# A change to a kernel

A Trainium2 kernel in Tile. Each change is traced through the code before it is run; then its result is given, and at the end why.

## The inputs

From the reference program:

~~~python
D_MODEL = 1024
BATCH = 1
SEQ = 512
DEPTH = 2
CTX_LEN = 256
GRID_W = 64
HEAD_DIM = 64
ATTN_HEADS = 8
ATTN_KV_HEADS = 2
ATTN_GROUP = ATTN_HEADS // ATTN_KV_HEADS
WINDOW = 128
ATTN_BLOCK = 128
RET_HEADS = 8
RET_DK = 64
RET_DV = 64
RET_CHUNK = 128
FOURIER_GROUPS = 4
FOURIER_DIM = 128
ATTN_WIDTH = ATTN_HEADS * HEAD_DIM
KV_WIDTH = ATTN_KV_HEADS * HEAD_DIM
RET_QK_WIDTH = RET_HEADS * RET_DK
RET_WIDTH = RET_HEADS * RET_DV
FOURIER_WIDTH = FOURIER_GROUPS * FOURIER_DIM
N_BRANCH = 3
IN_WIDTHS = (ATTN_WIDTH, KV_WIDTH, KV_WIDTH, RET_QK_WIDTH, RET_QK_WIDTH, RET_WIDTH, RET_WIDTH, FOURIER_WIDTH, N_BRANCH * D_MODEL)
IN_COLS = sum(IN_WIDTHS)
N_GROUPS = 4
EXPERTS_PER_GROUP = 8
N_EXPERTS = N_GROUPS * EXPERTS_PER_GROUP
TOP_K = 2
EXPERT_HIDDEN = 512
MOE_BLOCK = 128
ROPE_BASE = 10000.0
NORM_EPS = 1e-6
GN_EPS = 1e-5
kernel_name = "hybrid_flow_backbone"
F32 = jnp.float32
_drawn_inputs = setup_inputs
def setup_inputs(seed: int = 0) -> dict:
    key = jax.random.key(seed)
    ks = jax.random.split(key, 24)
    D = D_MODEL
    nrm = lambda k, shape, s: jax.random.normal(k, shape, F32) * s
    base_logit = jnp.asarray(np.log(2.0 ** (5 + np.arange(RET_HEADS)) - 1.0).astype(np.float32))
    return {
        'x': nrm(ks[0], (BATCH, SEQ, D), 1.0),
        'c': nrm(ks[1], (BATCH, D), 1.0),
        'ctx': nrm(ks[2], (BATCH, CTX_LEN, D), 1.0),
        'c_ctx': nrm(ks[3], (D,), 1.0),
        'norm_mix': 1.0 + nrm(ks[4], (DEPTH, D), 0.05),
        'norm_ffn': 1.0 + nrm(ks[5], (DEPTH, D), 0.05),
        'w_ada': nrm(ks[6], (DEPTH, D, 6 * D), 0.5 * D ** -0.5),
        'b_ada': nrm(ks[7], (DEPTH, 6 * D), 0.02),
        'w_in': nrm(ks[8], (DEPTH, D, IN_COLS), D ** -0.5),
        'attn_sink': nrm(ks[9], (DEPTH, ATTN_HEADS), 0.5),
        'ret_decay_fwd': base_logit[None, :] + nrm(ks[10], (DEPTH, RET_HEADS), 0.1),
        'ret_decay_bwd': base_logit[None, :] + nrm(ks[11], (DEPTH, RET_HEADS), 0.1),
        'w_branch_attn': nrm(ks[12], (DEPTH, ATTN_WIDTH, D), ATTN_WIDTH ** -0.5),
        'w_branch_fourier': nrm(ks[13], (DEPTH, FOURIER_WIDTH, D), FOURIER_WIDTH ** -0.5),
        'w_branch_ret': nrm(ks[14], (DEPTH, RET_WIDTH, D), RET_WIDTH ** -0.5),
        'w_out': nrm(ks[15], (DEPTH, D, D), D ** -0.5),
        'w_router_group': nrm(ks[16], (DEPTH, D, N_GROUPS), D ** -0.5),
        'b_router_group': nrm(ks[17], (DEPTH, N_GROUPS), 0.01),
        'w_router_expert': nrm(ks[18], (DEPTH, D, N_EXPERTS), D ** -0.5),
        'b_router_expert': nrm(ks[19], (DEPTH, N_EXPERTS), 0.01),
        'w_exp_gate': nrm(ks[20], (DEPTH, N_EXPERTS, D, EXPERT_HIDDEN), D ** -0.5),
        'w_exp_up': nrm(ks[21], (DEPTH, N_EXPERTS, D, EXPERT_HIDDEN), D ** -0.5),
        'w_exp_down': nrm(ks[22], (DEPTH, N_EXPERTS, EXPERT_HIDDEN, D), EXPERT_HIDDEN ** -0.5),
        'norm_final': 1.0 + nrm(ks[23], (D,), 0.05),
    }
def setup_inputs(seed=0):
    import zlib
    import numpy as np
    out = dict(_drawn_inputs(seed))
    spreads = {}
    factors = {'attn_sink': 25.303, 'b_router_group': 35.15, 'b_router_expert': 6.661}
    for name, (base, spread) in spreads.items():
        noise = np.random.default_rng([zlib.crc32(name.encode()), seed]).standard_normal(out[name].shape)
        drawn = base * np.exp(spread * noise) if base else spread * noise
        out[name] = __import__('jax').numpy.asarray(drawn.astype(out[name].dtype))
    for name, factor in factors.items():
        out[name] = (out[name] * factor).astype(out[name].dtype)
    return out
~~~

## The kernel

This version passes the check below. Parts that the changes do not touch are left out, as marked.

~~~python
import math
from contextlib import ExitStack
import numpy as np
import concourse.bass as bass
import concourse.tile as tile
from concourse import mybir
from concourse._compat import with_exitstack
F32 = mybir.dt.float32
R32 = mybir.dt.float32r
I32 = mybir.dt.int32
U32 = mybir.dt.uint32
AF = mybir.ActivationFunctionType
OP = mybir.AluOpType
AX = mybir.AxisListType
ET = mybir.EngineType
PSUM = bass.MemoryType.PSUM
DRAM = bass.MemoryType.DRAM
D = 1024
NT = 6
SYNC = mybir.DependencyInfo(mybir.DependencyClass.Sync, mybir.DependencyReason.DATA)
T = 768
NE = 32
NEG = -1.0e30
BIG = 4194304.0
NSL = (1, 2)
SLOTS = ([4, 6, 5, 4, 4, 4] + [3] * 6 + [2] * 16 + [1] * 4, [3] * 2 + [4] * 4 + [3] * 3 + [2] * 8 + [1] * 15)
T1_CA, T1_SA, T1_CR, T1_SR = 0, 512, 1024, 1536
T1_KA, T1_VA, T1_CEN = 0, 768, 1536
M_5, M_2, M_MID = 0, 128, 640
T2_LAT, T2_CTX, T2_CF, T2_ALT, T2_ALTC, T2_ROW, T2_ROWC, T2_N = 0, 1024, 1280, 1536, 1540, 1542, 1799, 1928
CP, _o = {}, 0
for _k, _n in (("ident", 128), ("tri", 128), ("iota1", 64), ("iota0", 32), ("i64", 16), ("kcon", 96), ("tok2", 6),
               ("hbm2", 2), ("zc", 2), ("bo", 2)):
    CP[_k] = (_o, _o + _n)
    _o += _n
T3_E1, T3_E2, T3_XF, T3_XB = 0, 128, 256, 384
def bcast_rows(ap_row, n, p=128):
    return bass.AP(tensor=ap_row.tensor, offset=ap_row.offset, ap=[[0, p], [1, n]])
def bmid(ap, n):
    return ap.unsqueeze(1).broadcast_to([ap.shape[0], n, ap.shape[1]])
def blast(ap, n):
    k = len(ap.shape)
    return ap.unsqueeze(k).broadcast_to(list(ap.shape) + [n])
@with_exitstack
def tile_backbone(ctx: ExitStack, tc: tile.TileContext, a: dict, out: bass.AP, stop=None, dbg=None):
    nc = tc.nc
    PE, ACT, DVE, POOL, SP = nc.tensor, nc.scalar, nc.vector, nc.gpsimd, nc.sync
    big = ctx.enter_context(tc.tile_pool(name="big", bufs=20))
    raws = ctx.enter_context(tc.tile_pool(name="raws", bufs=4))
    hls = ctx.enter_context(tc.tile_pool(name="hls", bufs=3))
    w2 = ctx.enter_context(tc.tile_pool(name="w2", bufs=7))
    cst = ctx.enter_context(tc.tile_pool(name="cst", bufs=1))
    sm = ctx.enter_context(tc.tile_pool(name="sm", bufs=2))
    psmm = ctx.enter_context(tc.tile_pool(name="psmm", bufs=3, space=PSUM))
    pssc = ctx.enter_context(tc.tile_pool(name="pssc", bufs=2, space=PSUM))
    pstr = ctx.enter_context(tc.tile_pool(name="pstr", bufs=2, space=PSUM))
    psov = ctx.enter_context(tc.tile_pool(name="psov", bufs=1, space=PSUM))
    drp = ctx.enter_context(tc.tile_pool(name="drp", bufs=1, space=DRAM))
    cnt = [0]
    def nm(s):
        cnt[0] += 1
        return f"{s}_{cnt[0]}"
    def unit(name, dtype=F32, n=2048):
        return big.tile([128, n], dtype, name=nm(name), tag="c8")
    def W2(name, n=512, dtype=F32):
        return w2.tile([128, n], dtype, name=nm(name), tag="w2")
    def ps(pool, tag):
        return pool.tile([128, 512], F32, name=nm(tag), tag=tag)
    def psm():
        return ps(psmm, "mm")
    def pss():
        return ps(pssc, "sc")
    def pst():
        return ps(pstr, "tr")
    def pso():
        return ps(psov, "ov")
    def small(n, name, dtype=F32, bufs=2):
        return sm.tile([128, n], dtype, name=nm(name), tag=name, bufs=bufs)
    def const(n, name, src=None, dtype=F32):
        t = cst.tile([128, n], dtype, name=name)
        if src is not None:
            SP.dma_start(t, src)
        return t
    mod_d = drp.tile([2, 2, 6144], F32, name="mod_d")
    h2_d = [drp.tile([2 * n, 512], F32, name=f"h2_d{n}") for n in (768, 512)]
    y_d = [drp.tile([4 * n, 512], F32, name=f"y_d{n}") for n in (768, 512)]
    x_d = drp.tile([512, 1024], F32, name="x_d")
# ... lines 88 to 92 left out
    ACT.dma_start(cp, a["cp"])
    for i, src in enumerate((a["x"][0:256, :], a["x"][256:512, :], a["ctx"])):
        ACT.dma_start(xin[i].rearrange("p (t c) -> p t c", t=2), src.rearrange("(t p) c -> p t c", p=128))
    ident, tri, iota1, iota0, i64 = (cp[:, CP[k][0]:CP[k][1]] for k in ("ident", "tri", "iota1", "iota0", "i64"))
    tok2, hbm2, zc, bo = (cp[:, CP[k][0]:CP[k][1]] for k in ("tok2", "hbm2", "zc", "bo"))
    kcon = cp[:, CP["kcon"][0]:CP["kcon"][1]].rearrange("p (k e) -> p k e", k=3)
    cs = cst.tile([128, 8 * 32], F32, name="cs", tag="V_")
# ... lines 100 to 107 left out
    def rsqrt(dst, src, n):
        POOL.tensor_tensor(dst, src, mhalf[:, 0:n], op=OP.pow)
    def ada_part(l, q, kc, acc, start, stop):
        w = unit("wada")
        SP.dma_start(w, a["w_ada"][l, q, kc])
        for c in range(4):
            PE.matmul(acc[c * 32:c * 32 + 32, :], cs3[:, kc, :], w[:, c * 512:c * 512 + 512],
                      start=start, stop=stop, skip_group_check=True)
# ... lines 116 to 130 left out
    def ada_feature(l, row):
        a1 = const(16, f"a1_{l}")
        b1 = const(16, f"b1_{l}")
        t = pst()
        for s in range(4):
            PE.transpose(t[:, s * 128:s * 128 + 128], row[:, s * 128:s * 128 + 128], ident)
        tv = t.rearrange("p (s w h m) -> p s w h m", s=4, w=2, h=2)
        for st in range(2):
            for w, dst in ((0, b1), (1, a1)):
                dv = dst[:, st * 8:st * 8 + 8].rearrange("p (h s) -> p h s", h=2)
                DVE.tensor_copy(dv, tv[:, :, w, :, st].transpose([0, 2, 1]))
        ab[l] = (a1, b1)
    def ada_now(l, q):
        acc = pso()
        for kc in range(8):
            ada_part(l, q, kc, acc, kc == 0, kc == 7)
        row = cst.tile([128, 512], F32, name=nm("arow"), tag="arow")
        SP.dma_start(row, a["b_ada"][l, q])
        DVE.tensor_tensor(row, acc, row, op=OP.add)
        ada_finish(l, q, row)
    def ada_steps():
        for l, q in ((0, 1), (0, 2), (1, 0), (1, 1)):
            row = cst.tile([128, 512], F32, name=nm("arow"), tag="arow")
# ... lines 154 to 161 left out
        row = cst.tile([128, 512], F32, name=nm("arow"), tag="arow")
# ... lines 163 to 181 left out
    def ada_step():
        next(ada_it, None)
    def mod_bcast(dst, l, st, which):
        SP.dma_start(dst, bcast_rows(mod_d[l, st:st + 1, which * 1024:which * 1024 + 1024], 1024))
    def split_load(src):
        r = raws.tile([128, 512], F32, name=nm("raw"), tag="raw")
        SP.dma_start(r, src)
        hl = hls.tile([128, 2, 512], R32, name=nm("hl"), tag="hl")
        ACT.copy(hl[:, 0], r)
        DVE.tensor_tensor(hl[:, 1], r, hl[:, 0].bitcast(F32), op=OP.subtract)
        return hl
    def split_to(dh, dl, src):
        ACT.copy(dh, src)
        DVE.tensor_tensor(dl, src, dh.bitcast(F32), op=OP.subtract)
# ... lines 196 to 202 left out
        for seg, xt, n, st in (parts if l == 0 else parts[::-1]):
# ... lines 204 to 228 left out
    def proj_pieces(l, todo):
        halves = [(i, hh) for i in range(len(todo)) for hh in range(2)]
        def load(j):
            i, hh = halves[j]
            return split_load(a["w_in"][l, todo[i][0], hh]).rearrange("p w (k c) -> p w k c", k=4)
        w = load(0)
        for j, (i, hh) in enumerate(halves):
            segs, use = todo[i][1:]
            if hh == 0:
                res = [psm() for _ in segs]
            nxt = load(j + 1) if j + 1 < len(halves) else None
            parts = [(o, s, range(4)) for o, s in zip(res, segs)]
            if len(parts) == 1:
                parts = [(*parts[0][0:2], range(0, 2)), (*parts[0][0:2], range(2, 4))]
            for m, (o, (h, lo, n), ks) in enumerate(parts):
                for k in ks:
                    kc = hh * 4 + k
                    wh, wl = w[:, 0, k, :], w[:, 1, k, :]
                    PE.matmul(o[:, 0:n], wh, h[kc], start=kc == 0, stop=False)
                    PE.matmul(o[:, 0:n], wh, lo[kc], start=False, stop=False)
                    PE.matmul(o[:, 0:n], wl, h[kc], start=False, stop=kc == 7)
                if hh and m == len(parts) - 1:
                    use([o[:, 0:n] for o, (_, _, n) in zip(res, segs)])
                yield
            w = nxt
    SWAP = [(i + 16) % 32 for i in range(32)]
    def rot(dst, p, cos, sin):
        s = W2("shuf")
        DVE.tensor_tensor(dst, p, cos, op=OP.mult)
        DVE.stream_shuffle(s, p, SWAP)
        POOL.tensor_tensor(s, s, sin, op=OP.mult)
        POOL.tensor_tensor(dst, dst, s, op=OP.add)
    def to_tokens(dst, src, segs, by=None):
        for lo, n in segs:
            t = pst()
            for i in range(n):
                if by is None:
                    PE.transpose(t[:, i * 128:i * 128 + 128], src(lo + i), ident)
                else:
                    PE.matmul(t[:, i * 128:i * 128 + 128], src(lo + i), by, start=True, stop=True)
            ACT.copy(dst[:, lo:lo + n, :], t[:, 0:n * 128].rearrange("p (i c) -> p i c", i=n))
# ... lines 270 to 273 left out
        DVE.tensor_tensor(e, e, x, op=OP.max)
        ACT.activation(e, e, AF.Exp, scale=-1.0)
        DVE.tensor_scalar(z, e, 2.0, None, op0=OP.add)
        DVE.reciprocal(z, z)
        DVE.tensor_tensor(z, z, e, op=OP.mult)
        DVE.tensor_tensor(z2, z, z, op=OP.mult)
# ... lines 280 to 283 left out
        DVE.tensor_tensor(p, p, z, op=OP.mult)
        DVE.tensor_scalar(z, x, 0.0, None, op0=OP.min)
        DVE.scalar_tensor_tensor(dst, p, -2.0, z, op0=OP.mult, op1=OP.add)
    decay = {}
    def decay_logs(l):
        dec = small(16, "dec", bufs=1)
        SP.dma_start(dec, bcast_rows(a["dec"][l:l + 1], 16))
        lg = cst.tile([128, 16], F32, name=f"lg{l}", tag="lg")
        log_sigmoid(lg, dec, 16)
        decp = small(8, "decp", bufs=1)
        for hf in range(2):
            src = a["decp"][l, hf:hf + 1]
            SP.dma_start(decp[hf * 64:hf * 64 + 64, :],
                         bass.AP(tensor=src.tensor, offset=src.offset, ap=[[0, 64], [1, 8]]))
        lgp = cst.tile([128, 8], F32, name=f"lgp{l}", tag="lgp")
        log_sigmoid(lgp, decp, 8)
        g128 = cst.tile([128, 8], F32, name=f"g128{l}", tag="g128")
        ACT.activation(g128, lgp, AF.Exp, scale=128.0)
        Z = cst.tile([128, 16], F32, name=f"Z{l}", tag="Z")
        DVE.tensor_scalar(Z[:, 0:8], lg[:, 0:8], zc[:, 0:1], None, op0=OP.mult)
        DVE.tensor_scalar(Z[:, 8:16], lg[:, 8:16], zc[:, 1:2], None, op0=OP.mult)
        ACT.activation(Z, Z, AF.Exp)
        DVE.tensor_scalar(Z, Z, 0.125, None, op0=OP.mult)
        sink = cst.tile([128, 8], F32, name=f"sink{l}", tag="sink")
        SP.dma_start(sink, bcast_rows(a["sink"][l:l + 1], 8))
        nsink = cst.tile([128, 8], F32, name=f"nsink{l}", tag="nsink")
        DVE.tensor_scalar(nsink, sink, -1.0, None, op0=OP.mult)
        return lg, lgp, g128, Z, sink, nsink
    def decay_tables(lg, lgp):
        misc = unit("misc")
        t3 = W2("t3")
        SP.dma_start(t3, a["t3"])
        E1, E2 = t3[:, T3_E1:T3_E1 + 128], t3[:, T3_E2:T3_E2 + 128]
        Dt = misc[:, 0:1024].rearrange("p (h i) -> p h i", h=8)
        XI = misc[:, 1024:2048].rearrange("p (g d i) -> p g d i", g=4, d=2)
        for h in range(8):
            DVE.tensor_scalar(Dt[:, h, :], E1, lg[:, h:h + 1], None, op0=OP.mult)
            DVE.scalar_tensor_tensor(Dt[:, h, :], E2, lg[:, 8 + h:9 + h], Dt[:, h, :], op0=OP.mult, op1=OP.add)
        ACT.activation(misc[:, 0:1024], misc[:, 0:1024], AF.Exp)
        DVE.tensor_scalar(misc[:, 0:1024], misc[:, 0:1024], 0.125, None, op0=OP.mult)
        for p in range(4):
            for d in range(2):
                src = t3[:, T3_XF + d * 128:T3_XF + d * 128 + 128]
                ACT.activation(XI[:, p, d, :], src, AF.Exp, scale=lgp[:, p * 2 + d:p * 2 + d + 1])
        return Dt, XI
    def layer(l, xt_l, xt_c):
        full = l == 0
        NS = NSL[l]
        TL = [0, 1, 2, 3, 4, 5] if full else [2, 3, 4, 5]
        TN = len(TL) * 128
        lat, cx = make_h(l, xt_l, xt_c)
        both = [cx, lat]
# ... lines 336 to 340 left out
        CA, SA = rope[:, T1_CA:T1_CA + 512], rope[:, T1_SA:T1_SA + 512]
        CR, SR = rope[:, T1_CR:T1_CR + 512], rope[:, T1_SR:T1_SR + 512]
# ... lines 343 to 350 left out
        def o_tiles(b):
            oT[b] = [unit("oh" + b, R32), unit("ol" + b, R32)]
            if full:
                octx[b] = unit("oc" + b, R32)
        def o_ap(b, w, g, ctx_):
            if ctx_:
                return octx[b][:, (w * 4 + g) * 256:(w * 4 + g) * 256 + 256]
            return oT[b][w][:, g * 512:g * 512 + 512]
# ... lines 359 to 385 left out
        def ret_chain(p, st):
# ... lines 387 to 389 left out
            SD = rb[:, 0:1536].rearrange("p (h t i) -> p h t i", h=2, t=6)
# ... lines 391 to 397 left out
            def inner(lo, n):
                sc = [pss(), pss()]
                for i in range(n):
                    ts = slice((lo + i) * 128, (lo + i) * 128 + 128)
                    for h in range(2):
                        hs = slice(h * 64, h * 64 + 64)
                        PE.matmul(sc[h][:, i * 128:i * 128 + 128], k[hs, ts], q[hs, ts], start=True, stop=True)
                for h in range(2):
                    DVE.tensor_tensor(SD[:, h, lo:lo + n, :], sc[h][:, 0:n * 128].rearrange("p (t i) -> p t i", t=n),
                                      bmid(Dt[:, p * 2 + h, :], n), op=OP.mult)
# ... lines 408 to 480 left out
        def q_ap(g):
            return sa[g % 2][:, 1280:2048]
        def att_q(g, r):
            q = q_ap(g)
            rot(q[:, lsl], r[-1], CA, SA)
            if full:
                ACT.copy(q[:, csl], r[0])
        def att(k, g, qt):
            q = q_ap(g)
            S = sa[k % 3][:, 0:1280].rearrange("p (h n) -> p h n", h=2)
            PT = pa[k % 2][:, 0:1280].rearrange("p (u q) -> p u q", q=128)
# ... lines 492 to 496 left out
            W = nk * 128
# ... lines 498 to 558 left out
        def attention(fill, pieces):
            todo = [(g, qt) for g in range(4) for qt in ((2, 3, 4, 5, 0, 1) if full else (2, 3, 4, 5))]
            run, done = [], 0
            for k in range(len(todo) + 2):
                old = run[k - 2] if k >= 2 else iter(())
                new = att(k, *todo[k]) if k < len(todo) else iter(())
                run.append(new)
                next(new, None)
                next(old, None)
                next(new, None)
                next(old, None)
                while done < pieces and done * len(todo) <= k * pieces:
                    next(fill)
                    done += 1
                next(old, None)
        def fou_take(fu, r):
            for o, seg in zip(r, ([csl, lsl] if full else [lsl])):
                ACT.copy(fu[:, seg], o)
        def fou(g, fu, t2):
            fb = unit("fb")
            CF = t2[:, T2_CF:T2_CF + 256]
            def seg(u, N, o0, o1, tc_, talt, trow, c_):
                M = N // 2
                nt = M // 128
                fold = fb[:, o0:o0 + N].rearrange("p (w n) -> p w n", w=2)
                AB = fb[:, o1:o1 + N].rearrange("p (t w c) -> p t w c", t=nt, w=2)
# ... lines 585 to 589 left out
                for i in range(nt):
                    for w in range(2):
                        PE.matmul(o1_[:, (i * 2 + w) * 128:(i * 2 + w) * 128 + 128], fold[:, w, i * 128:i * 128 + 128],
                                  CF[:, w * 128:w * 128 + 128], start=True, stop=True)
                ACT.copy(fb[:, o1:o1 + N], o1_[:, 0:N])
                e, o = pss(), pss()
                PE.matmul(e[:, M + 4:M + 6], CF[:, 0:128], u[:, M:M + 2], start=True, stop=True)
                a_ = small(1, "ss")
                DVE.tensor_copy(a_, e[:, M + 4:M + 5])
                for i in range(nt):
                    PE.matmul(e[:, 0:M], AB[:, i, 0, :], tab[:, i, 0, :], start=i == 0, stop=i == nt - 1,
                              skip_group_check=True)
                for i in range(nt):
                    PE.matmul(e[:, M:M + 2], AB[:, i, 0, :], t2[:, talt + i * 2:talt + i * 2 + 2],
                              start=i == 0, stop=i == nt - 1, skip_group_check=True)
                for i in range(nt):
                    PE.matmul(o[:, 0:M], AB[:, i, 1, :], tab[:, i, 1, :], start=i == 0, stop=i == nt - 1)
                es = W2("es", M + 2)
                DVE.scalar_tensor_tensor(es[:, 0:M + 1], t2[:, trow:trow + M + 1], a_, e[:, 0:M + 1],
                                         op0=OP.mult, op1=OP.add)
                f = W2("ff", N)
                DVE.tensor_tensor(f[:, 0:M], es[:, 0:M], o[:, 0:M], op=OP.subtract)
                DVE.tensor_copy(f[:, M:M + 1], es[:, M:M + 1])
                DVE.tensor_tensor(f[:, M + 1:N], es[:, M - 1:0:-1], o[:, M - 1:0:-1], op=OP.add)
                split_to(o_ap("F", 0, g, c_), o_ap("F", 1, g, c_), f)
            seg(fu[:, lsl], 512, 0, 768, T2_LAT, T2_ALT, T2_ROW, False)
            if full:
                seg(fu[:, csl], 256, 512, 1280, T2_CTX, T2_ALTC, T2_ROWC, True)
        def kv():
            pc, pl = proj(l, 16, both)
            rot(ka[:, lsl], pl, CA, SA)
            ACT.copy(ka[:, csl], pc)
            yield
            pc, pl = proj(l, 17, both)
            vc, vl = W2("vac", 256), W2("val")
            ACT.copy(vc, pc)
            ACT.copy(vl, pl)
            yield
            to_tokens(va, lambda i: (vc[:, i * 128:i * 128 + 128] if i < 2 else vl[:, (i - 2) * 128:(i - 1) * 128]),
# ... lines 629 to 633 left out
        for _ in ret_proj(0, st):
            pass
        done = None
        for p in range(4):
# ... lines 638 to 641 left out
            for _ in (ret_proj(p + 1, nxt) if p < 3 else kv()):
                if done is not None:
                    next(done, None)
                    done = None
                next(chain, None)
            st, done = nxt, chain
        for _ in done:
            pass
        o_tiles("A")
        pa = [unit("pa"), unit("pa")]
        SP.dma_start(mask, a["t1"][:, 2048:3072])
        fuu = unit("fu")
        fus = [fuu[:, 0:768], fuu[:, 768:1536]]
        tiles = [(18 + g, qsegs, lambda r, g=g: att_q(g, r)) for g in (1, 2, 3)]
        tiles += [(22 + g, qsegs, lambda r, g=g: fou_take(fus[g], r)) for g in (0, 1)]
        attention(proj_pieces(l, tiles), 4 * len(tiles))
        o_tiles("F")
        t2 = unit("t2")
        SP.dma_start(t2[:, 0:T2_N], a["t2"])
        def gates(bi, d):
            res = []
            for o in proj(l, 26 + d * 3 + bi, qsegs):
                sg = W2("sg", o.shape[1])
                ACT.activation(sg, o, AF.Sigmoid)
                res.append(sg)
            return res
        ahead = []
        for g in range(4):
            if 0 < g < 3:
                fou_take(fus[(g + 1) % 2], proj(l, 22 + g + 1, qsegs))
            if g >= 2:
                ahead.append(gates(0, g - 2))
            fou(g, fus[g % 2], t2)
        if dbg is not None and stop == f"o{l}":
            for i, b in enumerate("RAF"):
                for w in range(2):
                    SP.dma_start(dbg[i, :, w * 2048:w * 2048 + 2048], oT[b][w].bitcast(F32))
                if full:
                    SP.dma_start(dbg[i, :, 4096:6144], octx[b].bitcast(F32))
            return None
        yl_ = [unit("yl"), unit("yl")]
        yl = [yl_[d // 4][:, (d % 4) * 512:(d % 4) * 512 + 512] for d in range(8)]
        if full:
            yc_ = unit("yc")
            yc = [yc_[:, d * 256:d * 256 + 256] for d in range(8)]
        for bi, b in enumerate("RAF"):
            if bi == 2:
                yHL_ = [[unit("yH", R32), unit("yH", R32)], [unit("yL", R32), unit("yL", R32)]]
# ... lines 690 to 693 left out
            for d in range(8):
                gp = ahead.pop(0) if ahead else gates(bi, d)
                w = split_load(a["w_br"][l, bi, d]).rearrange("p w (k c) -> p w k c", k=4)
                srcs = ([(True, 256, yc), (False, 512, yl)] if full else [(False, 512, yl)])
                for sg, (cx_, n, yacc) in zip(gp, srcs):
                    p = psm()
                    for k in range(4):
                        PE.matmul(p[:, 0:n], w[:, 0, k, :], o_ap(b, 0, k, cx_), start=k == 0, stop=False)
                        PE.matmul(p[:, 0:n], w[:, 0, k, :], o_ap(b, 1, k, cx_), start=False, stop=False)
                        PE.matmul(p[:, 0:n], w[:, 1, k, :], o_ap(b, 0, k, cx_), start=False, stop=k == 3)
                    y = yacc[d]
                    if bi == 0:
                        DVE.tensor_tensor(y, sg, p[:, 0:n], op=OP.mult)
                    else:
                        DVE.tensor_tensor(sg, sg, p[:, 0:n], op=OP.mult)
                        POOL.tensor_tensor(y, y, sg, op=OP.add)
                    if bi == 2:
                        dst = yC if cx_ else yHL
                        split_to(dst[0][d], dst[1][d], y)
        xl_ = [unit("xl"), unit("xl")]
        xt = {2 + i: xl_[i // 2][:, (i % 2) * 1024:(i % 2) * 1024 + 1024] for i in range(4)}
        g1_ = unit("g1")
        g1 = [g1_[:, 0:1024], g1_[:, 1024:2048]]
        mod_bcast(g1[0], l, 0, 2)
        if full:
            mod_bcast(g1[1], l, 1, 2)
            xc_ = unit("xc")
            for i in range(2):
                xt[i] = xc_[:, i * 1024:i * 1024 + 1024]
                SP.dma_start(xt[i], a["ctx"][i * 128:i * 128 + 128, :])
        for i in range(4):
            SP.dma_start(xt[2 + i], (a["x"] if full else x_d)[i * 128:i * 128 + 128, :])
        m2_ = [unit("m2a"), unit("m2b")]
        m2 = [[u[:, 0:1024], u[:, 1024:2048]] for u in m2_]
# ... lines 728 to 730 left out
        wr = cst.tile([128, 8, 40], F32, name=f"wr{l}", tag="wr")
        SP.dma_start(wr, a["w_r"][l])
        br = cst.tile([128, 40], F32, name=f"br{l}", tag="br")
        SP.dma_start(br, bcast_rows(a["b_r"][l:l + 1], 40))
        POH = cst.tile([128, 3, NT, NE], F32, name=f"POH_{l}", tag="arow")
        P1, OH1, OH2 = (POH[:, i] for i in range(3))
        Vs = cst.tile([128, NT, NS, 3], F32, name=f"Vs_{l}", tag="Vs_")
        pw = cst.tile([128, 4, NT], F32, name=f"pw_{l}", tag="pw_")
        Ms = cst.tile([128, NE], F32, name=f"Ms_{l}", tag="Ms_")
        DVE.memset(Ms, 0.0)
        def norm2(t):
# ... lines 742 to 789 left out
            M = small(32, "M")
# ... lines 791 to 810 left out
        def wout(qd):
            wq = [unit("wqH", R32).rearrange("p (k c) -> p k c", k=8), unit("wqL", R32).rearrange("p (k c) -> p k c", k=8)]
            for k2 in range(4):
                r = raws.tile([128, 512], F32, name=nm("raw"), tag="raw")
                SP.dma_start(r, a["w_out"][l, qd, k2])
                r3 = r.rearrange("p (k c) -> p k c", k=2)
                ks = slice(k2 * 2, k2 * 2 + 2)
                split_to(wq[0][:, ks, :], wq[1][:, ks, :], r3)
            return wq
        def mix(qd, wq, t):
            H, Lo = yC if t < 2 else yHL
            tsl = slice((t if t < 2 else t - 2) * 128, (t if t < 2 else t - 2) * 128 + 128)
            p = psm()
            for k in range(8):
                PE.matmul(p[:, 0:256], H[k][:, tsl], wq[0][:, k, :], start=k == 0, stop=False)
                PE.matmul(p[:, 0:256], Lo[k][:, tsl], wq[0][:, k, :], start=False, stop=False)
                PE.matmul(p[:, 0:256], H[k][:, tsl], wq[1][:, k, :], start=False, stop=k == 7)
            tmp = W2("yo", 256)
            cs_ = slice(qd * 256, qd * 256 + 256)
            DVE.tensor_tensor(tmp, p[:, 0:256], g1[1 if t < 2 else 0][:, cs_], op=OP.mult)
            POOL.tensor_tensor(xt[t][:, cs_], xt[t][:, cs_], tmp, op=OP.add)
# ... lines 832 to 836 left out
        def wload(e, parts=range(6)):
            res = []
            for j in parts:
                n, j = ("w_gu", j) if j < 4 else ("w_d", j - 4)
                src = a[n][l, e:e + 1] if isinstance(e, int) else a[n][l, bass.ds(e, 1)]
                src = src[0, j // 2] if n == "w_gu" else src[0]
                t = unit(n)
                d = SP.dma_start(t, src[:, (j % 2) * 2048:(j % 2) * 2048 + 2048])
                if len(queue) >= 4:
                    tc.add_manual_dep(d.ins, queue[-4].ins.name, SYNC,
                                      reason="few transfers of weights stand before a gather")
                queue.append(d)
                res.append(t)
            return res
        wq2 = [wout(2), wout(3)]
        early = 0
        first = wload(0, range(early))
# ... lines 854 to 874 left out
        t0 = TL[0]
        NP = len(TL)
        PR = cst.tile([128, NT, NE], F32, name=f"PR_{l}", tag="wr")
        V = cst.tile([128, NT, NE, 3], F32, name=f"V_{l}", tag="V_")
        ts = slice(t0, 6)
        DVE.tensor_copy(V[:, ts, :, 0], blast(tok2[:, 0:NP], NE))
        rk = cst.tile([128, 4, NE], F32, name=f"rk_{l}", tag="rk_")
        order, rank, over, boff = (rk[:, i, :] for i in range(4))
        oi = cst.tile([128, NE + 8], I32, name=f"oi_{l}", tag="oi_")
        xgs = []
        for _ in range(3):
            t = hls.tile([128, 2, 512], F32, name=nm("xg"), tag="hl")
# ... lines 887 to 893 left out
        for j, sz in enumerate((64, 32)):
# ... lines 895 to 901 left out
        def slots(ohs, sz, Ve):
            nb, nq = len(ohs), 128 // sz
            m = 64.0 / sz
            ip = pso()
            for b in range(nb):
                for i in range(NP):
                    for q in range(nq):
                        PE.matmul(ip[q * sz:q * sz + sz, b * 4:b * 4 + 3], ohs[b][:, i * sz:i * sz + sz], Ve(t0 + i),
                                  start=i == 0, stop=i == NP - 1, skip_group_check=True)
            iv = ip[:, 0:nb * 4].rearrange("p (b w) -> p b w", b=nb)
            e0, gfl = small(3, "e0")[:, 0:nb], small(3, "gfl")[:, 0:nb]
            gd, ws = small(6, "gd", I32, bufs=6), small(9, "wsl", bufs=6)
            gi, di = gd[:, 0:nb], gd[:, 3:3 + nb]
            j = sz == 32
            DVE.tensor_scalar(e0, iv[:, :, 0], 0.0, BIG, op0=OP.is_equal, op1=OP.mult)
            DVE.tensor_scalar(gfl, iv[:, :, 0], m, hbm2[:, j:j + 1], op0=OP.mult, op1=OP.add)
            DVE.tensor_tensor(gfl, gfl, e0, op=OP.add)
            DVE.tensor_copy(gi, gfl)
            DVE.scalar_tensor_tensor(di, iv[:, :, 1], m, gfl, op0=OP.mult, op1=OP.add)
            DVE.tensor_copy(ws[:, 0:nb], iv[:, :, 2])
            if full:
                DVE.tensor_scalar(ws[:, 3:3 + nb], iv[:, :, 0], 514.0, None, op0=OP.is_ge)
                DVE.tensor_scalar(ws[:, 6:6 + nb], ws[:, 3:3 + nb], -1.0, 1.0, op0=OP.mult, op1=OP.add)
            return gi, di, ws.rearrange("p (w b) -> p b w", w=3)
        nx = [0]
        def gather(gi, b, sz):
            xg = xgs[nx[0] % 6][:, 0:sz * 8]
            nx[0] += 1
            POOL.indirect_dma_start(out=xg, out_offset=None, in_=h2_d[l].rearrange("r (a c) -> (r a) c", c=sz * 8),
                                    in_offset=bass.IndirectOffsetOnAxis(ap=gi[:, b:b + 1], axis=0),
                                    bounds_check=128 // sz * TN - 1, oob_is_err=False)
            return xg
        def hot(col, o, sz):
            oh = W2("oh", NP * sz)
            DVE.scalar_tensor_tensor(oh.rearrange("p (t s) -> p t s", t=NP), blast(col, sz), -1.0 * o,
                                     bmid(iota1[:, 0:sz], NP), op0=OP.add, op1=OP.is_equal)
            return oh
        def prep(r):
            n = SLOTS[l][r]
            col = (P1 if r < NS else PR)[:, t0:6, r]
            res = []
            for sz, os_ in ((64, range(0, n // 2 * 64, 64)), (32, [n // 2 * 64] * (n % 2))):
                if len(os_):
                    gi, di, ws = slots([hot(col, o, sz) for o in os_], sz, lambda t: (Vs if r < NS else V)[:, t, r, :])
                    res += [(gather(gi, b, sz), sz, di[:, b:b + 1], ws[:, b, :]) for b in range(len(os_))]
            return res
# ... lines 948 to 961 left out
        DVE.tensor_reduce(rc, gt, axis=AX.X, op=OP.add)
# ... lines 963 to 965 left out
        rr = perm[0:32, 96:192]
        DVE.tensor_scalar(rr[:, 0:32], iota0[0:32], rc, ev, op0=OP.is_equal, op1=OP.mult)
        DVE.tensor_scalar(rr[:, 32:64], ident[0:32, 0:32], rc, None, op0=OP.mult)
        DVE.tensor_scalar(rr[:, 64:96], iota0[0:32], rc, cc, op0=OP.is_equal, op1=OP.mult)
        pr = pso()
        PE.matmul(pr[:, 0:96], ones[0:32, :], rr, start=True, stop=True)
        DVE.tensor_copy(oi[:, 0:32], pr[:, 0:32])
        DVE.tensor_copy(rk[:, 0:3, :], pr[:, 0:96].rearrange("p (k e) -> p k e", k=3))
        pre = [prep(r) for r in range(NS)]
        w12 = perm[:, 256:640].rearrange("p (k t e) -> p k t e", k=2, t=6)[:, :, ts]
        OH = POH[:, 1:3, ts]
        sh = [128, 2, NP, NE]
        pos = pw[:, 0:2, ts]
        rt2 = small(12, "rt").rearrange("p (k t) -> p k t", k=2)[:, :, ts]
        DVE.tensor_tensor(w12, OH, rank.unsqueeze(1).unsqueeze(1).broadcast_to(sh), op=OP.mult)
        DVE.tensor_reduce(rt2, w12, axis=AX.X, op=OP.add)
        DVE.tensor_tensor(OH, iota0.unsqueeze(1).unsqueeze(1).broadcast_to(sh), blast(rt2, NE), op=OP.is_equal)
        for dst, w in ((PR[:, ts], pos), (V[:, ts, :, 2], pw[:, 2:4, ts])):
            DVE.tensor_tensor(w12, OH, blast(w, NE), op=OP.mult)
            DVE.tensor_tensor(dst, w12[:, 0], w12[:, 1], op=OP.add)
        DVE.tensor_scalar(V[:, ts, :, 1], OH[:, 1], 2.0 * TN, None, op0=OP.mult)
        DVE.tensor_tensor(over, over, kcon[:, 1 + l, :], op=OP.subtract)
        xb = perm[:, 640:640 + 384].rearrange("p (e j) -> p e j", j=12)
        DVE.tensor_tensor(xb, blast(over, 12), bmid(i64[:, 0:12], 32), op=OP.is_gt)
        DVE.tensor_reduce(over, xb, axis=AX.X, op=OP.add)
        DVE.tensor_copy(boff, kcon[:, 1 + l, :])
        tot = small(1, "tot")
        DVE.tensor_reduce(tot, over, axis=AX.X, op=OP.add)
        DVE.tensor_copy(oi[:, 32:33], tot)
        def take(xg, sz):
            nj, nq = sz // 16, 128 // sz
            tp = pst()
            for j in range(nj):
                PE.transpose(tp[:, j * 128:j * 128 + 128], xg[:, j * 128:j * 128 + 128], ident)
            xT = W2("xT", sz * 8)
            xv = xT.rearrange("p (q j s) -> p q j s", q=nq, j=nj)
            tv = tp[:, 0:nj * 128].rearrange("p (j q s) -> p q j s", j=nj, q=nq)
            ACT.copy(xv[:, 0:nq // 2], tv[:, 0:nq // 2])
            DVE.tensor_copy(xv[:, nq // 2:], tv[:, nq // 2:])
            return xT
        def hidden(xT, sz, wg):
            nq, n = 128 // sz, sz * 8
            p1 = psm()
            for k in range(8):
                w = wg[k // 2][:, (k % 2) * 1024:(k % 2) * 1024 + 1024]
                for q in range(nq):
                    PE.matmul(p1[q * sz:q * sz + sz, 0:n], xT[:, k * sz:k * sz + sz], w[:, q * n:q * n + n],
                              start=k == 0, stop=k == 7, skip_group_check=True)
            pv = p1[:, 0:n].rearrange("p (s w c) -> p s w c", w=2, c=128)
            sg = W2("act", n // 2)
            sv = sg.rearrange("p (s c) -> p s c", c=128)
            ACT.activation(sv, pv[:, :, 0, :], AF.Silu)
            DVE.tensor_tensor(sv, sv, pv[:, :, 1, :], op=OP.mult)
            return sg
        def turn(sg, sz):
            n = sz * 4
            tp = pst()
            for j in range(n // 128):
                PE.transpose(tp[:, j * 128:j * 128 + 128], sg[:, j * 128:j * 128 + 128], ident)
            aT = W2("aT", n)
            DVE.tensor_copy(aT, tp[:, 0:n])
            return aT
        def give(aT, sz, wd, di, ws):
            nq, n, ns = 128 // sz, sz * 8, sz // 32
            p2 = psm()
            for k in range(4):
                q_, j = k // ns, k % ns
                w = wd[k // 2][:, (k % 2) * 1024:(k % 2) * 1024 + 1024]
                for q in range(nq):
                    PE.matmul(p2[q * sz:q * sz + sz, 0:n], aT[:, j * 128 + q_ * sz:j * 128 + q_ * sz + sz],
                              w[:, q * n:q * n + n], start=k == 0, stop=k == 3, skip_group_check=True)
            y = raws.tile([128, 512], F32, name=nm("y"), tag="raw")[:, 0:n]
            g = g2[sz][0]
            if full:
                g = W2("g2s", n)
                ACT.activation(g, g2[sz][1], AF.Copy, scale=ws[:, 2:3])
                DVE.scalar_tensor_tensor(g, g2[sz][0], ws[:, 1:2], g, op0=OP.mult, op1=OP.add)
            DVE.scalar_tensor_tensor(y, p2[:, 0:n], ws[:, 0:1], g, op0=OP.mult, op1=OP.mult)
            s = POOL.indirect_dma_start(out=y_d[l].rearrange("r (a c) -> (r a) c", c=n),
                                        out_offset=bass.IndirectOffsetOnAxis(ap=di, axis=0),
                                        in_=y, in_offset=None, bounds_check=256 // sz * TN - 1, oob_is_err=False)
            for o in scat:
                tc.declare_no_dep(s.ins, o.ins, reason="each row of y is one slot's")
            scat.append(s)
        seq, rest = list(range(NS)), list(range(NS, NE))
        while rest:
            seq.append(rest.pop())
            if rest and len(seq) > NS + 3:
                seq.append(rest.pop(0))
        last, xT = None, None
        pre += [prep(r) for r in seq[NS:2]]
        for i, r in enumerate(seq):
            e = r if r < NS else nc.values_load(oi[0:1, r:r + 1], engines=[ET.SP], min_val=0, max_val=NE - 1)
            w = wload(e) if i else first
            wg, wd = w[:4], w[4:]
            blocks = pre.pop(0)
            if max(2, NS) <= i + 2 < NE:
                pre.append(prep(seq[i + 2]))
            for j, (xg, sz, di, ws) in enumerate(blocks):
                if xT is None:
                    xT = take(xg, sz)
                nxt = blocks[j + 1] if j + 1 < len(blocks) else (pre[0][0] if pre else None)
                sg = hidden(xT, sz, wg)
                aT = turn(*last[:2]) if last else None
                xT = take(*nxt[:2]) if nxt else None
                if last:
                    give(aT, *last[1:])
                last = (sg, sz, wd, di, ws)
        give(turn(*last[:2]), *last[1:])
        if full:
            decay[1] = decay_logs(1)
            decay[1] = decay[1], decay_tables(*decay[1][0:2])
        left = nc.values_load(oi[0:1, 32:33], min_val=0, max_val=2 * TN // 64)
        with tc.For_i(0, left, 1):
            m8, mi, mf = small(8, "m8"), small(8, "mi", U32), small(2, "mf")
            sel, tmp = small(32, "sel", bufs=1), small(32, "M")
            DVE.max(m8, over)
            DVE.max_index(mi, m8, over)
            DVE.tensor_copy(mf[:, 0:1], mi[:, 0:1])
            DVE.tensor_scalar(sel, iota0, mf[:, 0:1], None, op0=OP.is_equal)
            DVE.tensor_tensor(over, over, sel, op=OP.subtract)
            eo = small(2, "eo")
            for j, v in enumerate((order, boff)):
                DVE.tensor_tensor(tmp, v, sel, op=OP.mult)
                DVE.tensor_reduce(eo[:, j:j + 1], tmp, axis=AX.X, op=OP.add)
            DVE.scalar_tensor_tensor(boff, sel, 64.0, boff, op0=OP.mult, op1=OP.add)
            DVE.tensor_copy(oi[:, 33:34], eo[:, 0:1])
            w = wload(nc.values_load(oi[0:1, 33:34], engines=[ET.SP], min_val=0, max_val=NE - 1))
            wg, wd = w[:4], w[4:]
            cols = W2("cols")
            vt = cols[:, 0:192].rearrange("p (t e) -> p t e", t=6)[:, ts]
            vc = cols[:, 192:192 + 18].rearrange("p (t w) -> p t w", w=3)
            pcol = cols[:, 216:222]
            for v, dst in ((PR[:, ts], pcol[:, ts]), (V[:, ts, :, 1], vc[:, ts, 1]), (V[:, ts, :, 2], vc[:, ts, 2])):
                DVE.tensor_tensor(vt, v, bmid(sel, NP), op=OP.mult)
                DVE.tensor_reduce(dst, vt, axis=AX.X, op=OP.add)
            DVE.tensor_copy(vc[:, ts, 0], tok2[:, 0:NP])
            DVE.tensor_scalar(pcol[:, ts], pcol[:, ts], eo[:, 1:2], None, op0=OP.subtract)
            gi, di, ws = slots([hot(pcol[:, ts], 0, 64)], 64, lambda t: vc[:, t, :])
            give(turn(hidden(take(gather(gi, 0, 64), 64), 64, wg), 64), 64, wd, di[:, 0:1], ws[:, 0, :])
        xs = {}
        yv = y_d[l].rearrange("(k r h) c -> r k (h c)", k=2, h=2)
        for t in TL:
            yb = unit("yb").rearrange("p (k c) -> p k c", k=2)
            SP.dma_start(yb, yv[(t - t0) * 128:(t - t0) * 128 + 128])
            x = xt[t]
            DVE.tensor_tensor(yb[:, 0], yb[:, 0], yb[:, 1], op=OP.add)
            DVE.tensor_tensor(x, x, yb[:, 0], op=OP.add)
            if full and t >= 2:
                SP.dma_start(x_d[(t - 2) * 128:(t - 1) * 128, :], x)
            ss = rstd_x(x, yb[:, 1])
            xs[t] = yb[:, 0]
            if full:
                DVE.tensor_scalar(xs[t], x, ss, None, op0=OP.mult)
            else:
                DVE.scalar_tensor_tensor(xs[t], x, ss, nf, op0=OP.mult, op1=OP.mult)
                SP.dma_start(out[(t - 2) * 128:(t - 1) * 128, :], xs[t])
        return xs
    def rstd_x(x, tmp):
        ss = small(1, "ssn", bufs=6)
        ACT.activation(tmp, x, AF.Square, accum_out=ss)
        DVE.tensor_scalar(ss, ss, 1.0 / D, 1e-6, op0=OP.mult, op1=OP.add)
        rsqrt(ss, ss, 1)
        return ss
    sq = unit("sq")
    xt = {t: (xt_c[t] if t < 2 else xt_l[t - 2]) for t in range(6)}
    for t in (2, 3, 4, 5, 0, 1):
        ss = rstd_x(xt[t], sq[:, 0:1024])
        DVE.tensor_scalar(xt[t], xt[t], ss, None, op0=OP.mult)
    with tc.high_priority():
        ada_now(0, 0)
    decay[0] = decay_logs(0), None
    for l in range(2):
        xt = layer(l, [xt[t] for t in range(2, 6)], [xt[t] for t in range(2)])
        if xt is None:
            return
def _consts():
# ... lines 1143 to 1146 left out
    def put(k, v):
        cp[:, CP[k][0]:CP[k][1]] = v
    put("ident", np.eye(128))
    put("tri", np.triu(np.ones((128, 128))))
    put("iota1", np.arange(64)[None, :] + 1)
    put("iota0", np.arange(32)[None, :])
    put("i64", np.arange(16)[None, :] * 64)
    kc = np.zeros((3, 32), f)
    kc[0] = 31 - np.arange(32)
    kc[1], kc[2] = 32 * np.array(SLOTS[0]), 32 * np.array(SLOTS[1])
    put("kcon", kc.reshape(1, 96))
    put("tok2", 2 * (np.arange(6)[None, :] * 128 + p + 1))
# ... lines 1159 to 1170 left out
    row, col = np.floor(pos / 64).astype(f), (np.arange(512) % 64).astype(f)
    def table(p, n):
        inv = (f(10000.0) ** (-np.arange(n, dtype=f) / f(n))).astype(f)
        ang = (p[:, None] * inv[None, :]).astype(f).astype(np.float64)
        return np.cos(ang).T.astype(f), np.sin(ang).T.astype(f)
    (rc, rs), (cc, cs_), (qc, qs) = table(row, 16), table(col, 16), table(pos, 32)
    CA = np.concatenate([rc, rc, cc, cc] * 2)
    SA = np.concatenate([-rs, rs, -cs_, cs_] * 2)
    CR = np.concatenate([qc[:16], qc[:16], qc[16:], qc[16:]] * 2)
    SR = np.concatenate([-qs[:16], qs[:16], -qs[16:], qs[16:]] * 2)
# ... lines 1181 to 1183 left out
    lo, up = np.where(j >= i, 0, NEG), np.where(j <= i, 0, NEG)
# ... lines 1185 to 1191 left out
    def dft(n, m, cols):
        k = (np.arange(n)[:, None] * np.arange(cols)[None, :]) % m
        co, si = np.cos(2 * np.pi * k / m), np.sin(2 * np.pi * k / m)
        si[(2 * k) % m == 0] = 0
        return co, si
    tabs, alts, rows = [], [], []
# ... lines 1198 to 1209 left out
def _layout(i):
    f = np.float32
    A = {k: np.asarray(v) for k, v in i.items()}
# ... lines 1213 to 1228 left out
    QA, KA, VA, QR, KR, VR, GR, FU, GT = 0, 512, 640, 768, 1280, 1792, 2304, 2816, 3328
# ... lines 1230 to 1273 left out
def build(arrays, stop=None):
# ... lines 1275 to 1277 left out
    for name, v in arrays.items():
        aps[name] = nc.dram_tensor(f"in_{name}_dram", v.shape, mybir.dt.from_np(v.dtype), kind="ExternalInput").ap()
    out = nc.dram_tensor("out_0_dram", (512, 1024), F32, kind="ExternalOutput").ap()
    dbg = None
    if stop is not None:
        dbg = nc.dram_tensor("dbg", (4, 128, 6144), F32, kind="ExternalOutput").ap()
# ... lines 1284 to 1286 left out
def kernel(**inputs):
    from concourse.bass_utils import run_bass_kernel_spmd as _run
    arrays = _layout(inputs)
    nc = build(arrays)
    r = _run(nc, [{f"in_{k}_dram": v for k, v in arrays.items()}], core_ids=[0])
    return r.results[0]["out_0_dram"].reshape(1, 512, 1024)
~~~

## The check

Each version is built for the chip and then run in the instruction-level simulator with its race detector on. The run must end, and the outputs must be finite and agree with the reference within bounds. A version can fail by a data race, a semaphore race, a deadlock, NaN or inf, wrong values, a read of memory that it has not written, or a refusal by the build. The simulator fills memory that was never written with NaN and refuses most reads of bytes that still belong to an earlier tile. Tile gives a tile its slot at its first write; tiles of one tag take their slots in the order in which the code first writes them, while other ready work may be reordered; a deadlock over slots is found when the kernel is built.

## Change 1, to the kernel above

~~~diff
--- before.py
+++ after.py
@@ -23,7 +23,7 @@
 NEG = -1.0e30
 BIG = 4194304.0
 NSL = (1, 2)
-SLOTS = ([4, 6, 5, 4, 4, 4] + [3] * 6 + [2] * 16 + [1] * 4, [3] * 2 + [4] * 4 + [3] * 3 + [2] * 8 + [1] * 15)
+SLOTS = ([4, 6, 5, 4, 4, 4] + [3] * 6 + [2] * 16 + [1] * 3 + [2], [3] * 2 + [4] * 4 + [3] * 3 + [2] * 8 + [1] * 14 + [2])
 T1_CA, T1_SA, T1_CR, T1_SR = 0, 512, 1024, 1536
 T1_KA, T1_VA, T1_CEN = 0, 768, 1536
 M_5, M_2, M_MID = 0, 128, 640
@@ -656,6 +656,9 @@
         tiles += [(22 + g, qsegs, lambda r, g=g: fou_take(fus[g], r)) for g in (0, 1)]
         attention(proj_pieces(l, tiles), 4 * len(tiles))
         o_tiles("F")
+        zero = W2("zero")
+        POOL.memset(zero, 0.0)
+        SP.dma_start(y_d[l].rearrange("(k p) c -> p k c", p=128), bmid(zero, y_d[l].shape[0] // 128))
         t2 = unit("t2")
         SP.dma_start(t2[:, 0:T2_N], a["t2"])
         def gates(bi, d):
@@ -1025,7 +1028,7 @@
             aT = W2("aT", n)
             DVE.tensor_copy(aT, tp[:, 0:n])
             return aT
-        def give(aT, sz, wd, di, ws):
+        def rows(aT, sz, wd, ws):
             nq, n, ns = 128 // sz, sz * 8, sz // 32
             p2 = psm()
             for k in range(4):
@@ -1041,22 +1044,27 @@
                 ACT.activation(g, g2[sz][1], AF.Copy, scale=ws[:, 2:3])
                 DVE.scalar_tensor_tensor(g, g2[sz][0], ws[:, 1:2], g, op0=OP.mult, op1=OP.add)
             DVE.scalar_tensor_tensor(y, p2[:, 0:n], ws[:, 0:1], g, op0=OP.mult, op1=OP.mult)
+            return y
+        def give(aT, sz, wd, di, ws):
+            y, n = rows(aT, sz, wd, ws), sz * 8
             s = POOL.indirect_dma_start(out=y_d[l].rearrange("r (a c) -> (r a) c", c=n),
                                         out_offset=bass.IndirectOffsetOnAxis(ap=di, axis=0),
                                         in_=y, in_offset=None, bounds_check=256 // sz * TN - 1, oob_is_err=False)
             for o in scat:
                 tc.declare_no_dep(s.ins, o.ins, reason="each row of y is one slot's")
             scat.append(s)
-        seq, rest = list(range(NS)), list(range(NS, NE))
+        seq, rest = list(range(NS)), list(range(NS, NE - 1))
         while rest:
             seq.append(rest.pop())
             if rest and len(seq) > NS + 3:
                 seq.append(rest.pop(0))
         last, xT = None, None
+        seq.append(NE - 1)
+        def number(r):
+            return r if r < NS else nc.values_load(oi[0:1, r:r + 1], engines=[ET.SP], min_val=0, max_val=NE - 1)
         pre += [prep(r) for r in seq[NS:2]]
-        for i, r in enumerate(seq):
-            e = r if r < NS else nc.values_load(oi[0:1, r:r + 1], engines=[ET.SP], min_val=0, max_val=NE - 1)
-            w = wload(e) if i else first
+        for i, r in enumerate(seq[:-1]):
+            w = wload(number(r)) if i else first
             wg, wd = w[:4], w[4:]
             blocks = pre.pop(0)
             if max(2, NS) <= i + 2 < NE:
@@ -1071,10 +1079,12 @@
                 if last:
                     give(aT, *last[1:])
                 last = (sg, sz, wd, di, ws)
+            if full and i == NE - 6:
+                decay[1] = decay_logs(1)
+            if full and i == NE - 4:
+                decay[1] = decay[1], decay_tables(*decay[1][0:2])
+        wl = wload(number(NE - 1))
         give(turn(*last[:2]), *last[1:])
-        if full:
-            decay[1] = decay_logs(1)
-            decay[1] = decay[1], decay_tables(*decay[1][0:2])
         left = nc.values_load(oi[0:1, 32:33], min_val=0, max_val=2 * TN // 64)
         with tc.For_i(0, left, 1):
             m8, mi, mf = small(8, "m8"), small(8, "mi", U32), small(2, "mf")
@@ -1103,20 +1113,49 @@
             DVE.tensor_scalar(pcol[:, ts], pcol[:, ts], eo[:, 1:2], None, op0=OP.subtract)
             gi, di, ws = slots([hot(pcol[:, ts], 0, 64)], 64, lambda t: vc[:, t, :])
             give(turn(hidden(take(gather(gi, 0, 64), 64), 64, wg), 64), 64, wd, di[:, 0:1], ws[:, 0, :])
+        yv = y_d[l].rearrange("(k r h) c -> r k (h c)", k=2, h=2)
+        ybs = {}
+        for t in TL:
+            ybs[t] = unit("yb").rearrange("p (k c) -> p k c", k=2)
+            SP.dma_start(ybs[t], yv[(t - t0) * 128:(t - t0) * 128 + 128])
+        place = []
+        for lo in range(0, NP, 4):
+            n = min(4, NP - lo)
+            oh, tp = W2("oh4", n * 128), pst()
+            sh = [128, n, 2, 64]
+            DVE.tensor_tensor(oh.rearrange("p (t q s) -> p t q s", t=n, q=2),
+                              PR[:, t0 + lo:t0 + lo + n, NE - 1].unsqueeze(2).unsqueeze(3).broadcast_to(sh),
+                              iota1.unsqueeze(1).unsqueeze(1).broadcast_to(sh), op=OP.is_equal)
+            for j in range(n):
+                PE.transpose(tp[:, j * 128:j * 128 + 128], oh[:, j * 128:j * 128 + 128], ident)
+            pl = W2("place", n * 128)
+            ACT.copy(pl, tp[:, 0:n * 128])
+            place += [pl[:, j * 128:j * 128 + 128] for j in range(n)]
+        (_, sz, _, ws), = pre[0]
+        yl = rows(turn(hidden(xT, sz, wl[:4]), sz), sz, wl[4:], ws)
         xs = {}
-        yv = y_d[l].rearrange("(k r h) c -> r k (h c)", k=2, h=2)
-        for t in TL:
-            yb = unit("yb").rearrange("p (k c) -> p k c", k=2)
-            SP.dma_start(yb, yv[(t - t0) * 128:(t - t0) * 128 + 128])
-            x = xt[t]
-            DVE.tensor_tensor(yb[:, 0], yb[:, 0], yb[:, 1], op=OP.add)
-            DVE.tensor_tensor(x, x, yb[:, 0], op=OP.add)
-            if full and t >= 2:
-                SP.dma_start(x_d[(t - 2) * 128:(t - 1) * 128, :], x)
+        for i, t in enumerate(TL):
+            yb, x = ybs[t], xt[t]
+            pb = [psm(), psm()] if i % 2 == 0 else [pss(), pss()]
+            both_ = not full and i % 2
+            for j in range(2):
+                for k in ((0, 1) if both_ else (1,)):
+                    PE.matmul(pb[j], ident, yb[:, k, j * 512:j * 512 + 512], start=k == 0 or not both_, stop=False,
+                              skip_group_check=True)
+            for q in range(2):
+                qs = slice(q * 64, q * 64 + 64)
+                PE.matmul(pb[q], place[i][qs], yl[qs], start=False, stop=True, skip_group_check=True)
+            if not both_:
+                DVE.tensor_tensor(x, x, yb[:, 0], op=OP.add)
+            for j in range(2):
+                js = slice(j * 512, j * 512 + 512)
+                DVE.tensor_tensor(x[:, js], x[:, js], pb[j], op=OP.add)
             ss = rstd_x(x, yb[:, 1])
             xs[t] = yb[:, 0]
             if full:
-                DVE.tensor_scalar(xs[t], x, ss, None, op0=OP.mult)
+                if t >= 2:
+                    POOL.dma_start(x_d[(t - 2) * 128:(t - 1) * 128, :], x)
+                ACT.activation(xs[t], x, AF.Copy, scale=ss)
             else:
                 DVE.scalar_tensor_tensor(xs[t], x, ss, nf, op0=OP.mult, op1=OP.mult)
                 SP.dma_start(out[(t - 2) * 128:(t - 1) * 128, :], xs[t])
~~~

### Trace

1. The hunks, in order.
- `SLOTS`: rank 31 goes from 1 to 2 in both layers. This feeds `prep` and `kcon`.
- New `zero` tile (tag w2), a POOL memset, and an SP DMA that zeroes `y_d[l]`.
- `give` is split into `rows` (psmm, raws, w2) and the scatter.
- `seq` puts rank 31 last, and the loop runs `seq[:-1]`.
- `decay_logs(1)` and `decay_tables` move into the loop at i = 26 and i = 28. `wl = wload(...)` takes 6 c8 units before `For_i`.
- After `For_i`: all `yb` loads first (c8), then `oh4`/`place` (w2, pstr), `yl` from `rows`, and a tail with `pb` in psmm/pssc. The `x_d` store moves to POOL and the scale to ACT.

2. Do the counts agree? Layer 0 has 6+6+16+3+1 = 32 entries, layer 1 has 2+4+3+8+14+1 = 32. `prep(31)` with n = 2 gives `range(0, 64, 64)`, one 64-block, and `[64] * 0`, no 32-block. So `(_, sz, _, ws), = pre[0]` unpacks one block with sz = 64. `kcon` becomes 64 for rank 31, so `over` and `boff` send only positions above 64 to `For_i`, matching the `iota1` range 1..64.

3. The loop by hand. Layer 0: `pre` starts as prep(0), prep(seq[1]). At i = 0 prep(seq[2]) is appended. At i = 29 prep(seq[31]) is appended. At i = 30, 32 < 32 is false, `pre` holds only rank 31, and `nxt = pre[0][0]` makes `xT = take(...)` for it. That `xT` (w2) lives across `For_i` and is read by `hidden(xT, sz, wl[:4])`. Its `ws` is written by `slots` under tag wsl before this read.

4. Zeroing. Rank-31 tokens are no longer scattered, so their rows of `y_d` need a writer. The destination is [128, 24, 512] for 3072 rows and [128, 16, 512] for 2048 rows, each element once. The source repeats with step 0 in a middle dim; the Trainium skill, "DMA: Bandwidth & Descriptors", allows a repeating source. `y_d` is a pool tile, so memset, zero DMA, scatters and `yb` loads are tracked. `declare_no_dep` covers only members of `scat`, and the zero DMA is not appended to it.

5. Moved decay work. The tags lg, lgp, g128, Z, sink and nsink have one slot each. Their layer-0 readers are retention and attention, both finished before the expert loop. `misc` takes one c8 unit from i = 28 on. The printed c8 holders in the loop are xl 2, xc 1, misc 1, plus 6 weights per expert, under 20.

6. Does c8 suffice in the layer-0 tail? Held across `For_i`: xl 2, xc 1, misc 1, wl 6, which is 10, and the body loads 6 more, 16. After it: 10 + 6 `yb` = 16. Further holders (`g2`, `nf`, m2) are defined in left-out lines, so the total cannot be closed. The printed holders leave four slots.

7. w2, 7 slots. Across `For_i`: `xT` plus the short-lived body tiles cols, oh, xT, act, aT, g2s, of which about three live together. After it: xT, place twice, oh4, act, aT, g2s, at most 7 even if none were freed, and each oh4 is freed by its transposes. psmm: p1 and p2 are freed once `yl` is written, and each even tile then holds 2 of 3.

8. `place` values. `oh[p, t, q, s]` is 1 where the rank-31 position of token p equals s+1, repeated for q = 0, 1. After the transpose the rows are (q, s) and the columns are tokens. `yl` holds slot s on partition q·64+s with columns q·512.., since `w[:, q * n:q * n + n]` goes to `p2[q * sz:...]`. `place[i][qs]` against `yl[qs]` therefore gives half q of each token's row. Empty slots have zero columns in `place`. Their gathered rows are skipped by the bounds check, leaving old `xg` contents whose first writer is left out; the weight `ws[:, 0:1]` is 0 there.

9. Accumulation flags. With `both_` false, k = 1 has start true, the place matmul adds, and DVE adds `yb[:, 0]`. With `both_` true (layer 1, i = 1, 3), k = 0 starts, k = 1 adds, place adds, and the DVE add is skipped. Each case sums yb0 + yb1 + yl once. `pb[0]` and `pb[1]` are separate tiles, hence separate banks, so neither start clears the other's bits. `rstd_x` overwrites `yb[:, 1]` after the tracked matmul reads.

10. Neighbours on PE in the tail. The order for i = 0 is: ident into pb[0] (rows 0–127), ident into pb[1] (rows 0–127), place[0:64] into pb[0] (rows 0–63), place[64:128] into pb[1] (rows 64–127). The last two are different row tiles but write different banks, the arrangement the `inner` code also uses with `sc[h]`.

11. Do two row tiles meet in one bank? Bank pb[0] gets a 128-row matmul and then a 64-row matmul at row 0; bank pb[1] gets a 128-row matmul and then a 64-row matmul at row 64. Two PE instructions are ordered by queue only. The Trainium skill, "PSUM — Partial Sum Buffer", records the collision for two writes from different row tiles of one tiling mode into one bank and quadrant. Here the pair in each bank is a full-array matmul and a 64-row matmul, two tiling modes, and their rows overlap: in `pb[1]` rows 64–127 belong to both. The skill's "TensorE: Matmul & The Clock Gate" states that matmuls start and end in program order and that concurrency comes from distinct row groups. With shared row groups, the pb[1] pair is not a pair of disjoint row tiles.

12. Across trips. Tile i = 2 takes the third psmm slot and one released after the DVE adds, and a 128-row matmul writes it first. The DVE reads of `pb[j]` are tracked against PE, and no ACT instruction touches `pb`.

13. Operand legality. The `oh4` op has three free dims with SBUF inputs starting at partition 0. `place[i][qs]` and `yl[qs]` share start partition 0 or 64. N is 512, one bank. The POOL DMA copies fp32 SBUF to fp32 DRAM with no cast. ACT Copy with a pointer scale reads `ss` after `rsqrt` writes it. `x_d` is read by layer 1 after the tracked POOL write.

14. Weighing. No fault follows from the printed lines. The riskiest new access is the 64-row matmul at row 64 into `pb[1]` behind the 128-row write of that bank. `pb = [psm(), psm()]` puts the two disjoint row tiles in separate banks, which closes it. Next in risk are slot pressure on c8 with `wl` held across `For_i`, where some holders are unseen, and the stale `xg` rows now entering a matmul through `yl`. The version is forecast to pass.

Verdict before the run: it passes the check (chance of passing: 66 in 100).

### Result

The version passed the check. It also gave the right result on a Trainium2 chip.

## Why change 1 passed

A near version failed with a data race:

~~~text
PsumBankConflict: PSUM bank conflict (core 0): PE WRITE(mm_2153_12974) and the earlier PE WRITE(mm_2153_12974) both use PSUM bank 2, partitions 0-31, and nothing orders them: the earlier instruction is PE instruction #7007 and engine PE is only synchronized with PE instructions through #7004. PSUM collision: two Tensor Engine matmuls from different row tiles (stationary operands at SBUF partitions 0 and 32, tiling mode 32x128) write the same PSUM bank quadrant (partitions 0-127 and 0-127) without ordering. The PE array runs different row tiles of one tiling mode concurrently; on trn2 this is NRT error 1004 (PSUM_COLLISION) at 4 or more fp32 columns per matmul and silently wrong sums at 1-2 c [cut]
~~~

From that version to this one:

~~~diff
--- before.py
+++ after.py
@@ -24,5 +24,5 @@
 BIG = 4194304.0
 NSL = (1, 2)
-SLOTS = ([4, 6, 5, 4, 4, 4] + [3] * 6 + [2] * 16 + [1] * 4, [3] * 2 + [4] * 4 + [3] * 3 + [2] * 8 + [1] * 15)
+SLOTS = ([4, 6, 5, 4, 4, 4] + [3] * 6 + [2] * 16 + [1] * 3 + [2], [3] * 2 + [4] * 4 + [3] * 3 + [2] * 8 + [1] * 14 + [2])
 T1_CA, T1_SA, T1_CR, T1_SR = 0, 512, 1024, 1536
 T1_KA, T1_VA, T1_CEN = 0, 768, 1536
@@ -1123,8 +1123,8 @@
             n = min(4, NP - lo)
             oh, tp = W2("oh4", n * 128), pst()
-            sh = [128, n, 4, 32]
-            DVE.tensor_tensor(oh.rearrange("p (t q s) -> p t q s", t=n, q=4),
+            sh = [128, n, 2, 64]
+            DVE.tensor_tensor(oh.rearrange("p (t q s) -> p t q s", t=n, q=2),
                               PR[:, t0 + lo:t0 + lo + n, NE - 1].unsqueeze(2).unsqueeze(3).broadcast_to(sh),
-                              iota1[:, 0:32].unsqueeze(1).unsqueeze(1).broadcast_to(sh), op=OP.is_equal)
+                              iota1.unsqueeze(1).unsqueeze(1).broadcast_to(sh), op=OP.is_equal)
             for j in range(n):
                 PE.transpose(tp[:, j * 128:j * 128 + 128], oh[:, j * 128:j * 128 + 128], ident)
@@ -1143,8 +1143,7 @@
                     PE.matmul(pb[j], ident, yb[:, k, j * 512:j * 512 + 512], start=k == 0 or not both_, stop=False,
                               skip_group_check=True)
-            for q in (0, 2, 1, 3):
-                qs = slice(q * 32, q * 32 + 32)
-                PE.matmul(pb[q // 2][:, (q % 2) * 256:(q % 2) * 256 + 256], place[i][qs], yl[qs], start=False, stop=True,
-                          skip_group_check=True)
+            for q in range(2):
+                qs = slice(q * 64, q * 64 + 64)
+                PE.matmul(pb[q], place[i][qs], yl[qs], start=False, stop=True, skip_group_check=True)
             if not both_:
                 DVE.tensor_tensor(x, x, yb[:, 0], op=OP.add)
~~~

The riskiest new place is the pair of placement matmuls in the tail, `PE.matmul(pb[q], place[i][qs], yl[qs], ...)`. With `qs = slice(q * 64, q * 64 + 64)` the operands start at partitions 0 and 64: two row tiles of one tiling mode, ordered only by the PE queue. The deciding rule is in the message and in the Trainium skill, "PSUM — Partial Sum Buffer": different row tiles of one tiling mode must not write one bank and quadrant unsynchronised. `pb = [psm(), psm()] if i % 2 == 0 else [pss(), pss()]` gives two tiles, hence two banks, and `pb[q]` sends each row tile to its own.

The near version kept the `SLOTS` entry of rank 31 at 1, which gives one 32-block, and looped `for q in (0, 2, 1, 3)` with `slice(q * 32, q * 32 + 32)` into `pb[q // 2]`. There q = 0 and q = 1, at partitions 0 and 32, write columns 0–255 and 256–511 of `pb[0]`. That matches the message: operands at partitions 0 and 32, mode 32x128, one `mm` tile, bank 2. Disjoint columns and the q = 2 matmul issued between them do not order the pair.

Raising the last `SLOTS` entry to 2 makes `prep` return one 64-block, leaving two row tiles for two banks. The chip run also gave the right result.

The trace in hindsight. The forecast holds, but four details are false. Step 6 says that `m2` is defined in left-out lines; `m2_ = [unit("m2a"), unit("m2b")]` is printed, so the counts of printed c8 units in steps 5 and 6 pass over two units whose last reader is not shown. Step 7's "at most 7 even if none were freed" counts `oh4` once; in layer 0 it is written twice, which makes 8, so the seven slots suffice only because tiles are released. Step 8's "zero columns in `place`" should be zero rows, since the rows of `place` are the slots and its columns are the tokens. Step 14 says that separate banks close the risk of the 64-row matmul behind the 128-row write of `pb[1]`; they close only the risk between the two 64-row tiles. Steps 10 and 11 decided it: the two disjoint row tiles write separate banks, which is the property the near version lacked. Step 11's reading of the 128-row and 64-row pair within one bank was an inference from two pages; the detector accepted it and the chip result was right. Step 6 (c8 holders) and step 8 (first writer of `xg`) rested on left-out lines, and step 7's live count in the loop body was an estimate. The build settles the c8 and w2 slot doubts; the finite, correct output settles the stale `xg` doubt for these inputs.

To carry over. When a change adds matmuls whose operands start at different partitions (row tiles of 32 or 64), list the PSUM tile that each one writes. Row tiles of one tiling mode must not write one bank and quadrant unsynchronised: separate column ranges of one bank, or another matmul issued in between, do not keep them apart.
